# A change to a kernel

A Trainium2 kernel in Tile for eight cores. Each change is traced through the code before it is run; then its result is given, and at the end why.

## The inputs

From the reference program:

~~~python
D_MODEL = 2048
BATCH = 1
SEQ = 256
DEPTH = 1
CHUNK = 64
MIX_WIDTH = D_MODEL
CONV_CH = MIX_WIDTH // 2
SSM_CH = MIX_WIDTH - CONV_CH
CONV_WIDTH = 31
SSM_GROUP_WIDTH = 16
SSM_GROUPS = SSM_CH // SSM_GROUP_WIDTH
SSM_STATE = 64
IN_COLS = 2 * CONV_CH + 2 * SSM_CH
N_GROUPS = 4
EXPERTS_PER_GROUP = 8
TOP_K = 2
D_EXPERT = 512
EPS = 1e-6
kernel_name = 'hymba_conformer_s5_hmoe_trunk'
~~~

The reference program's inputs, by name, type and shape, before any split over the cores:

~~~text
x: bfloat16 [1, 256, 2048]
c: bfloat16 [1, 2048]
w_ada: bfloat16 [1, 2048, 12288]
b_ada: bfloat16 [1, 12288]
norm1_g: bfloat16 [1, 2048]
w_in: bfloat16 [1, 2048, 4096]
conv_w: bfloat16 [1, 31, 1024]
conv_b: bfloat16 [1, 1024]
conv_ln_g: bfloat16 [1, 1024]
conv_ln_b: bfloat16 [1, 1024]
ssm_a_re: bfloat16 [1, 64, 64]
ssm_a_im: bfloat16 [1, 64, 64]
ssm_b_re: bfloat16 [1, 64, 64, 16]
ssm_b_im: bfloat16 [1, 64, 64, 16]
ssm_c_re: bfloat16 [1, 64, 16, 64]
ssm_c_im: bfloat16 [1, 64, 16, 64]
ssm_d: bfloat16 [1, 1024]
ssm_log_dt: bfloat16 [1, 64]
out_norm_conv_g: bfloat16 [1, 1024]
out_norm_ssm_g: bfloat16 [1, 1024]
w_out: bfloat16 [1, 2048, 2048]
norm2_g: bfloat16 [1, 2048]
router_group_w: bfloat16 [1, 2048, 4]
router_group_b: bfloat16 [1, 4]
router_expert_w: bfloat16 [1, 4, 2048, 8]
router_expert_b: bfloat16 [1, 4, 8]
exp_w_gate: bfloat16 [1, 4, 8, 2048, 512]
exp_w_up: bfloat16 [1, 4, 8, 2048, 512]
exp_w_down: bfloat16 [1, 4, 8, 512, 2048]
final_norm_g: bfloat16 [2048]
~~~

## The kernel

This version passes the check below. Parts that the changes do not touch are left out, as marked.

~~~python
import numpy as np
import ml_dtypes
import concourse.bass as bass
import concourse.tile as tile
from concourse import mybir
BF = mybir.dt.bfloat16
F32 = mybir.dt.float32
ALU = mybir.AluOpType
AF = mybir.ActivationFunctionType
AX = mybir.AxisListType
RG = [list(range(8))]
ALL8 = ("core_a", "core_b", "hbm")
EPS = 1e-6
MAGIC = 12582912.0
HOOK = None
def input_shard_spec():
    return {
        "conv_w": (None, None, ALL8),
        "conv_b": (None, ALL8),
        "conv_ln_g": (None, ALL8),
        "conv_ln_b": (None, ALL8),
        "ssm_a_re": (None, ALL8, None),
# ... lines 23 to 35 left out
def _const_table():
    q = np.arange(128)
    ident = np.eye(128)
    upper = (q[:, None] < q[None, :]).astype(np.float32)
    ones = np.ones((128, 128))
    same_i = (q[:, None] % 16 == q[None, :] % 16).astype(np.float32)
    gmask = ((q[:, None] // 64) == ((q[None, :] % 32) // 16)).astype(np.float32)
    iota = np.tile(np.arange(256)[None, :], (128, 1))
    e2 = np.zeros((128, 128))
    e2[64:80] = (q[:16, None] // 2) == (q[None, :] // 16)
    e8 = np.zeros((128, 128))
    e8[64:72] = q[:8, None] == (q[None, :] // 16)
    return np.concatenate(
        [ident, upper, ones, same_i, gmask, e2, e8, iota], axis=1
    ).astype(ml_dtypes.bfloat16)
def kernel(tc, ins, outs):
    nc = tc.nc
    V, S, T, G, SP = nc.vector, nc.scalar, nc.tensor, nc.gpsimd, nc.sync
    pid = nc.partition_id()
    out = outs[0]
    def dump(name, ap):
        if HOOK is not None:
            HOOK(nc, name, ap)
    stream = []
    def wload(o, i, depth=3):
        d = SP.dma_start(out=o, in_=i)
        if len(stream) >= depth:
            tc.add_manual_dep(
                d.ins,
                stream[-depth].ins.name,
                mybir.DependencyInfo(mybir.DependencyClass.Sync, mybir.DependencyReason.DATA),
                reason="stream window",
            )
        stream.append(d)
        return d
    with (
        tc.tile_pool(name="big", bufs=1) as big,
        tc.tile_pool(name="mo", bufs=1) as mo,
        tc.tile_pool(name="mid", bufs=1) as mid,
        tc.tile_pool(name="ps", bufs=1, space=bass.MemoryType.PSUM) as pp,
    ):
        K1 = 1024
        where = {}
        def put(pool, base, items):
            off = base
            for nm, kb in items:
                where[nm] = (pool, int(off))
                off += int(kb * 1024)
            return off
        put(big, 96.25 * K1, [("tab", 8), ("magT", 4), ("pa", 4), ("pb", 4), ("pc", 4), ("pd", 4), ("st1", 2), ("BT", 1), ("bb", 0.75)])
        where["bm1"] = (big, int(122 * K1))
        put(big, 80 * K1, [("g2row", 1)])
        put(big, 72 * K1, [("rre", 4), ("rim", 4)])
        for a, b in (("rnd", "pa"), ("junk", "pb"), ("diag", "pc"), ("q1", "pa"), ("q2", "pb"), ("q3", "pc"), ("q4", "pd"), ("bm0", "pd")):
            where[a] = where[b]
        put(mo, 0, [("wo", 8), ("Y", 16), ("XG", 8), ("LG", 2.5), ("dg", 8)])
        where["ypart"] = where["wo"]
        where["xg"] = where["dg"]
        put(mo, 8 * K1, [("sgm0", 2), ("sgm1", 2), ("hm0", 1), ("hm1", 1), ("hmT", 2), ("yE0", 2), ("yE1", 2), ("Sel", 1), ("SelW", 1), ("SWT", 1)])
        end = put(mo, 42.5 * K1, [("zp", 1.25), ("zz", 2), ("u", 1), ("gt", 1), ("sgt", 1), ("valB", 1), ("th", 1), ("yv", 1), ("gt2", 1), ("ys4", 1), ("yc2", 1), ("yhs", 1), ("yhc", 1), ("vr", 2)])
        end = max(end, put(mo, 42.5 * K1, [("xoT", 1), ("t1", 2), ("t2", 2), ("x1T", 2), ("x1gT", 2), ("sqx", 2), ("x1t", 2)]))
        end = max(end, put(mo, 42.5 * K1, [("ysl", 8), ("O", 8)]))
        end = put(mo, end, [("x1F", 2)])
        put(mo, 34.5 * K1, [("rB0", 1), ("rB1", 1), ("rb0", 1), ("rb1", 1), ("x1gb", 1), ("x1gt", 1)])
        where["stq1"] = where["th"]
        where["stq0"] = where["valB"]
        where["x2"] = where["sgm0"]
        where["sq2"] = where["sgm1"]
        where["of"] = where["hm0"]
        def at(shape, dt, name):
            pool, off = where[name]
            return pool.tile(shape, dt, name=name, offset=off)
        def bank(i, shape, dt=F32, name=None):
            return pp.tile(shape, dt, tag=f"bank{i}", name=name or f"bank{i}")
        sched = tc.manual_schedule(engines={mybir.EngineType.PE, mybir.EngineType.DVE, mybir.EngineType.Activation, mybir.EngineType.Pool, mybir.EngineType.SP})
        sched.__enter__()
        ct = mid.tile([46, 128], BF, name="ct")
        SP.dma_start(out=ct[0:16, :], in_=ins["c"][0].rearrange("(k p) -> k p", p=128))
        cst_d = nc.inline_tensor(_const_table(), name="cst_table")
        cst = mid.tile([128, 7 * 128 + 256], BF, name="cst")
        SP.dma_start(out=cst[:], in_=cst_d[:, :])
        ident, upper, ones, same_i, gmask, e2, e8 = [cst[:, 128 * i : 128 * (i + 1)] for i in range(7)]
        iota = cst[:, 896:1152]
        b6 = ins["b_ada"][0].rearrange("(m d) -> m d", m=6)
        ada6 = ins["w_ada"][0].rearrange("(k p) (m d) -> p k m d", p=128, m=6)
        def load_ada(m, kb):
            t = big.tile([128, 16, 256], BF, name=f"wada{m}", offset=int(kb * K1))
            for hh in range(2):
                wload(t[:, 8 * hh : 8 * hh + 8, :], ada6[:, 8 * hh : 8 * hh + 8, m, bass.ds(pid * 256, 256)])
            return t
        rta = mid.tile([8, 128], BF, name="rta")
        rt = mid.tile([37, 128], BF, name="rt")
        ldr = mid.tile([1, 8], BF, name="ldr")
        bts = mid.tile([128, 2, 4, 16], BF, name="bts")
        cts = mid.tile([128, 2, 2, 64], BF, name="cts")
        fr = mid.tile([72, 2, 256], BF, name="fr")
        RWb = mid.tile([128, 2, 36], BF, name="RWb")
        brow = mid.tile([1, 36], BF, name="brow")
        xo = mid.tile([128, 2, 256], BF, name="xo")
        xt = big.tile([128, 2, 2048], BF, name="xt", offset=64 * K1)
# ... lines 136 to 151 left out
        small += [
            (xo[:], xs[:, :, bass.ds(pid * 256, 256)]),
            (fr[64:72, 0, :], ins["final_norm_g"][:].rearrange("(r c) -> r c", r=8)),
            (fr[64:72, 1, :], b6[5].rearrange("(r c) -> r c", r=8)),
            (RWb[:, :, 0:4], ins["router_group_w"][0, bass.ds(pid * 256, 256), :].rearrange("(b p) g -> p b g", p=128)),
        ]
        for g in range(4):
            small.append((RWb[:, :, 4 + 8 * g : 12 + 8 * g], ins["router_expert_w"][0, g, bass.ds(pid * 256, 256), :].rearrange("(b p) e -> p b e", p=128)))
        small += [
            (brow[:, 0:4], ins["router_group_b"][:, :]),
            (brow[:, 4:36], ins["router_expert_b"][:, :, :].rearrange("o g e -> o (g e)")),
        ]
        def some_small(n):
            for o, i in small[:n]:
                SP.dma_start(out=o, in_=i)
            del small[:n]
        for b in range(2):
            wload(xt[:, b, :], xs[:, b, :])
        wada = [load_ada(0, 16)]
# ... lines 171 to 173 left out
        win = big.tile([128, 16, 3, 128], BF, name="win", offset=0)
        win3 = big.tile([128, 16, 128], BF, name="win3", offset=64 * K1)
# ... lines 176 to 182 left out
        wo = at([128, 16, 256], BF, "wo")
# ... lines 184 to 187 left out
        nhalf = mid.tile([128, 1], F32, name="nhalf")
        G.memset(nhalf[:], -0.5)
        def rsq(o, i):
            G.tensor_tensor(o, i, nhalf[:].to_broadcast([128, i.shape[-1]]), ALU.pow)
        identf = mid.tile([128, 128], F32, name="identf")
        V.tensor_copy(identf[:], ident)
        onesf = mid.tile([128, 128], F32, name="onesf")
        V.memset(onesf[:], 1.0)
        samef = mid.tile([128, 128], F32, name="samef")
        V.tensor_copy(samef[:], same_i)
        e2f = mid.tile([80, 128], F32, name="e2f")
        V.tensor_copy(e2f[64:80, :], e2[64:80, :])
        ev1 = mid.tile([128, 8, 4], F32, name="ev1")
        EV = mid.tile([128, 512], F32, name="EV")
        ev2 = EV[0:8, :]
        evq = EV[32:40, :].rearrange("r (i t) -> r i t", i=2)
        evg2 = EV[64:80, 0:256]
        evk = EV[96:104, 0:36]
        evsh = mid.tile([128, 8, 2], F32, name="evsh")
        Y = at([128, 2, 8, 512], BF, "Y")
        XG = at([128, 8, 512], BF, "XG")
        LG = at([128, 8, 74], F32, "LG")
        x1F = at([128, 2, 256], F32, "x1F")
        cctx = tc.collective(
            replica_groups=RG,
            shared_outs=[ev1[:], ev2, evsh[:], evg2, evk, evq, Y[:], XG[:], LG[:], x1F[:]],
            sems=8,
        )
        cc = cctx.__enter__()
        def bcast(sem, pairs, acquire, **kw):
            inc = 0
            for o, i, pat in pairs:
                inc += cc.remote_dma_broadcast_einops(o, i, remote_sem=cc.sems[sem], repeat=pat, **kw)
            cc.wait_inc(cc.sems[sem], inc, acquire=acquire)
        psc = bank(7, [128, 16], BF, "psc")
        T.transpose(psc[:], ct[0:16, :], ident[0:16, 0:16])
        cT = mid.tile([128, 46], F32, name="cT")
        V.tensor_copy(cT[:, 0:16], psc[:])
        th16 = mid.tile([128, 16], F32, name="th16")
# ... lines 227 to 229 left out
        chl = mid.tile([128, 16, 2], BF, name="chl")
        V.tensor_copy(chl[:, :, 0], th16[:])
        V.tensor_sub(chl[:, :, 1], th16[:], chl[:, :, 0])
        def colmods(ps, m):
            for b in range(2):
                for k in range(16):
                    T.matmul(ps[:, b, :], wada[m][:, k, 128 * b : 128 * b + 128], chl[:, k, :], start=k == 0, stop=k == 15)
        mods = mid.tile([128, 5, 2], F32, name="mods")
        psq = bank(7, [128, 8], BF, "psq")
        T.transpose(psq[:], rta[:], ident[0:8, 0:8])
        pra = mid.tile([128, 8], F32, name="pra")
        V.tensor_copy(pra[:], psq[:])
        psl = bank(7, [128, 8], F32, "psl")
        T.matmul(psl[:], ones[0:1, :], ldr[:], start=True, stop=True)
        sm = mid.tile([128, 24, 4], F32, name="sm")
        ldt, dtv, lr, li, mag, f0, cs, sn, nr, ni, den, fre, fim, t0, t1, t2 = [sm[:, i, :] for i in range(16)]
# ... lines 246 to 263 left out
        bcol = cT[:, 16:28].rearrange("p (b m) -> p m b", b=2)
        n2g = cT[:, 44:46]
        magT = at([128, 4, 256], F32, "magT")
# ... lines 267 to 269 left out
        ssx = mid.tile([128, 2], F32, name="ssx")
# ... lines 271 to 273 left out
        tab = at([128, 2, 4, 256], F32, "tab")
# ... lines 275 to 281 left out
        xT = big.tile([128, 16, 256], BF, name="xT", offset=72 * K1)
# ... lines 283 to 289 left out
        S.activation(cosT, sinT, AF.Sin, scale=3.1415925)
        S.activation(sinT, sinT, AF.Sin, scale=6.283185)
        S.activation(cosT, cosT, AF.Square)
        warm = mid.tile([128, 1], F32, name="warm")
# ... lines 294 to 317 left out
        bb = at([128, 3, 4, 16], F32, "bb")
        def fb(ap):
            return ap.unsqueeze(2).to_broadcast([128, 4, 16])
        G.tensor_tensor(bb[:, 0], bts[:, 0], fb(fre), ALU.mult)
# ... lines 322 to 328 left out
        rb = mid.tile([128, 256], F32, name="rb")
        V.tensor_copy(rb[:], psr[:])
        V.tensor_copy(cts[:, :, 1, :], cts[:, :, 0, :])
        CT = mid.tile([128, 3, 128], F32, name="CT")
# ... lines 333 to 342 left out
        pr_ = mid.tile([128, 37], F32, name="pr_")
        V.tensor_copy(pr_[:], psrt[:])
        dg = at([128, 31, 128], BF, "dg")
        prh = mid.tile([128, 31], F32, name="prh")
        V.tensor_scalar(prh[:], pr_[:, 0:31], 0.5, None, ALU.mult)
        zp = at([128, 2, 286], BF, "zp")
        V.memset(zp[:, :, 0:30], 0.0)
        gsc = mid.tile([128, 2], F32, name="gsc")
        V.tensor_scalar(gsc[:, 0:1], pr_[:, 34:35], 0.5, None, ALU.mult)
        V.tensor_scalar(gsc[:, 1:2], pr_[:, 35:36], 0.25, None, ALU.mult)
        gs = mid.tile([128, 16], F32, name="gs")
# ... lines 354 to 356 left out
        hT = big.tile([128, 16, 2, 258], BF, name="hT", offset=80 * K1)
# ... lines 358 to 360 left out
        psp = [bank(i, [128, 257], F32, f"psp{i}") for i in range(4)]
        def pmm(f, k):
            for a in range(2):
                T.matmul(psp[f][:], (win3[:, k, :] if f == 3 else win[:, k, f, :]), hT[:, k, a, 0:257], start=k == 0 and a == 0, stop=k == 15 and a == 1)
# ... lines 365 to 369 left out
        bp = mid.tile([128, 4], F32, name="bp")
        gm4 = gmask.rearrange("p (b g h) -> p b g h", b=4, g=2)
        bm2 = [at([128, 4, 2, 16], F32, f"bm{i}") for i in range(2)]
        BT = at([128, 2, 128], F32, "BT")
# ... lines 374 to 380 left out
        for k in range(16, 31):
            S.activation(dg[:, k, :], ident, AF.Copy, scale=prh[:, k : k + 1])
        def pbias(f, scale=None):
            if scale is None:
                V.tensor_copy(bp[:, f : f + 1], psp[f][:, 256:257])
            else:
                V.tensor_scalar(bp[:, f : f + 1], psp[f][:, 256:257], scale, None, ALU.mult)
            return bp[:, f : f + 1]
# ... lines 389 to 401 left out
        pa = at([128, 1024], F32, "pa")
        pb = at([128, 1024], F32, "pb")
        pc_ = at([128, 1024], F32, "pc")
        pd = at([128, 1024], F32, "pd")
        def prod(b):
            cl = slice(256 * b, 256 * b + 256)
            br, bi = bu[b][:, 0, :], bu[b][:, 1, :]
            V.tensor_tensor(pa[:, cl], cosT[:, cl], br, ALU.mult)
            V.tensor_tensor(pb[:, cl], sinT[:, cl], bi, ALU.mult)
            G.tensor_tensor(pa[:, cl], pa[:, cl], pb[:, cl], ALU.add)
            V.tensor_tensor(pc_[:, cl], cosT[:, cl], bi, ALU.mult)
            V.tensor_tensor(pd[:, cl], sinT[:, cl], br, ALU.mult)
            G.tensor_tensor(pc_[:, cl], pc_[:, cl], pd[:, cl], ALU.subtract)
        prod(0)
        valB = at([128, 256], F32, "valB")
# ... lines 417 to 419 left out
        th = at([128, 256], F32, "th")
# ... lines 421 to 428 left out
        for k in range(31):
            for a in range(2):
                T.matmul(psz[:], dg[:, k, :], zp[:, a, k : k + 256], start=k == 0 and a == 0, stop=k == 30 and a == 1)
        for k in range(6, 16):
            pmm(3, k)
        psm3 = bank(4, [128, 3, 2, 2], F32, "psm3")
        for m in range(3):
            colmods(psm3[:, m], 2 + m)
        psg2 = bank(5, [2, 256], F32, "psg2")
        for k in range(16):
            T.matmul(psg2[:], chl[:, k, :], wada[5][:, k, :], start=k == 0, stop=k == 15)
        xoT = at([128, 2, 256], BF, "xoT")
        psx = bank(6, [128, 2, 2, 128], BF, "psx")
        for c in range(2):
            for b in range(2):
                T.transpose(psx[:, c, b, :], xo[:, b, 128 * c : 128 * c + 128], ident)
        S.copy(xoT[:], psx[:].rearrange("p c b t -> p c (b t)"))
        zz = at([128, 2, 256], F32, "zz")
        S.activation(zz[:, 0, :], psz[:], AF.Identity, bias=pr_[:, 31:32])
        S.activation(zz[:, 1, :], psz[:], AF.Square, bias=pr_[:, 31:32])
        dump("zc", zz[:, 0, :])
        pss = bank(2, [1, 512], F32, "pss")
        T.matmul(pss[:], onesf[:, 0:1], zz[:].rearrange("p a t -> p (a t)"), start=True, stop=True)
        st1 = at([1, 512], F32, "st1")
        S.copy(st1[:], pss[:])
        bcast(1, [(ev2, st1[:], "R p f -> S (R p) f")], [ev2])
        g2row = at([2, 256], F32, "g2row")
        S.copy(g2row[:], psg2[:])
# ... lines 457 to 466 left out
        sgt = at([128, 256], F32, "sgt")
        V.tensor_tensor(sgt[:], psp[3][:, 0:256], rb[:], ALU.mult)
        S.activation(sgt[:], sgt[:], AF.Tanh, scale=0.5, bias=pbias(3, 0.5))
        psy = bank(1, [128, 256], F32, "psy")
        for n, (i, j) in enumerate(((0, 0), (1, 2), (2, 1), (3, 1))):
            for b in range(4):
                sl = slice(32 * b, 32 * b + 32)
                T.matmul(psy[sl, :], CT[:, j, sl], q[i][:, 256 * b : 256 * b + 256], start=n == 0, stop=n == 3, tile_position=(0, 32 * b))
        def row_stats(ps, lhs_rows, n, base):
            for j in range(n):
                T.matmul(ps[:, j : j + 1], lhs_rows[:, 128 * j : 128 * j + 128], onesf[base : base + 8, 0:1], start=True, stop=True, tile_position=(base, 0))
        def spread(ps, dgt, vals, n):
            V.tensor_tensor(dgt[:], identf[:].unsqueeze(1).to_broadcast([128, n, 128]), vals.unsqueeze(2).to_broadcast([128, n, 128]), ALU.mult)
            T.matmul(ps[:], onesf[:], dgt[:].rearrange("p a t -> p (a t)"), start=True, stop=True)
        psn1 = bank(2, [128, 4], F32, "psn1")
        row_stats(psn1, ev2, 4, 0)
        ms = mid.tile([128, 4], F32, name="ms")
        msq = mid.tile([128, 2], F32, name="msq")
        V.tensor_scalar(ms[:], psn1[:], 1.0 / 1024, None, ALU.mult)
        V.tensor_mul(msq[:], ms[:, 0:2], ms[:, 0:2])
        V.scalar_tensor_tensor(msq[:], ms[:, 2:4], EPS, msq[:], ALU.add, ALU.subtract)
        rsq(ms[:, 2:4], msq[:])
        V.scalar_tensor_tensor(ms[:, 0:2], ms[:, 0:2], -1.0, ms[:, 2:4], ALU.mult, ALU.mult)
        yv = at([128, 256], F32, "yv")
        V.scalar_tensor_tensor(yv[:], u[:], pr_[:, 36:37], psy[:], ALU.mult, ALU.add)
        dump("yv", yv[:])
        gt = at([128, 256], F32, "gt")
        V.tensor_tensor(gt[:], yv[:], yv[:], ALU.mult)
        V.tensor_scalar(gt[:], gt[:], 0.044715, 1.0, ALU.mult, ALU.add)
        V.tensor_tensor(gt[:], gt[:], yv[:], ALU.mult)
        S.activation(gt[:], gt[:], AF.Tanh, scale=0.7978845608028654)
        dgm = at([128, 4, 128], F32, "vr")
        psB = bank(2, [128, 512], F32, "psB")
        spread(psB, dgm, ms[:], 4)
        V.tensor_tensor(mods[:, 2:5], psm3[:, :, :, 0], bcol[:, 2:5], ALU.add)
        V.tensor_tensor(mods[:, 2:5], mods[:, 2:5], psm3[:, :, :, 1], ALU.add)
        gate1, sh2, sc2 = [mods[:, 2 + i, :] for i in range(3)]
        V.scalar_tensor_tensor(gt[:], gt[:], 1.0, yv[:], ALU.add, ALU.mult)
        ys4 = at([128, 256], F32, "ys4")
        V.scalar_tensor_tensor(ys4[:], sgt[:], 1.0, gt[:], ALU.add, ALU.mult)
        dump("ys", ys4[:])
        def send_half(i, y, hlname, sqname, sem):
            hl = at([128, 2, 256], BF, hlname)
            sq = at([128, 256], F32, sqname)
            S.activation(hl[:, 0, :], y[:], AF.Copy, scale=gsc[:, i : i + 1])
            V.scalar_tensor_tensor(hl[:, 1, :], y[:], gsc[:, i : i + 1], hl[:, 0, :], ALU.mult, ALU.subtract)
            S.activation(sq[:], y[:], AF.Square, scale=(0.5, 0.25)[i])
            ps = bank(7, [1, 256], F32, "psq2")
            T.matmul(ps[:], onesf[:, 0:1], sq[:], start=True, stop=True)
            st = at([1, 256], F32, f"stq{i}")
            V.tensor_copy(st[:], ps[:])
            bcast(
                sem,
                [(Y[:, i], hl[:].rearrange("p a t -> p (a t)"), "R p f -> S p R f"), (evq[:, i, :], st[:], "R p f -> S (R p) f")],
                [Y[:, i], evq[:, i, :]],
            )
        send_half(1, ys4, "yhs", "gt2", 2)
        V.tensor_tensor(zz[:, 0, :], zz[:, 0, :], psB[:, 256:512], ALU.mult)
        V.tensor_tensor(zz[:, 0, :], zz[:, 0, :], psB[:, 0:256], ALU.add)
        V.tensor_scalar(zz[:, 0, :], zz[:, 0, :], pr_[:, 32:33], pr_[:, 33:34], ALU.mult, ALU.add)
        S.activation(zz[:, 1, :], zz[:, 0, :], AF.Tanh, scale=0.5)
        yc2 = at([128, 256], F32, "yc2")
        V.scalar_tensor_tensor(yc2[:], zz[:, 1, :], 1.0, zz[:, 0, :], ALU.add, ALU.mult)
        dump("yc", yc2[:])
        send_half(0, yc2, "yhc", "gt2", 3)
        g2c = mid.tile([128, 2], F32, name="g2c")
        V.scalar_tensor_tensor(g2c[:], sc2, 1.0, n2g, ALU.add, ALU.mult)
        RWf = mid.tile([128, 2, 36], F32, name="RWf")
        V.tensor_copy(RWf[:], RWb[:])
        psk = bank(5, [1, 36], F32, "psk")
        for c in range(2):
            T.matmul(psk[:], sh2[:, c : c + 1], RWf[:, c, :], start=c == 0, stop=c == 1)
        krow = mid.tile([1, 36], F32, name="krow")
        V.scalar_tensor_tensor(krow[:], brow[:], 0.125, psk[:], ALU.mult, ALU.add)
        bcast(
            4,
            [
                (evsh[:], sh2, "R p f -> S p R f"),
                (evg2, g2row[:], "R p f -> S (R p) f"),
                (evk, krow[:], "R p f -> S (R p) f"),
            ],
            [evsh[:], evg2, evk],
        )
        t12 = [None, None]
        def out_half(i):
            psn2 = bank(6, [128, 2], F32, "psn2")
            row_stats(psn2, EV[32:40, 256 * i : 256 * i + 256], 2, 32)
            rc = mid.tile([128, 2], F32, name=f"rc{i}")
            V.tensor_scalar(rc[:], psn2[:], 1.0 / 1024, EPS, ALU.mult, ALU.add)
            rsq(rc[:], rc[:])
            psB2 = bank(4 + i, [128, 256], F32, "psB2")
            dgr = at([128, 2, 128], F32, f"rB{i}")
            spread(psB2, dgr, rc[:], 2)
            rB = at([128, 256], F32, f"rb{i}")
            S.copy(rB[:], psB2[:])
            acc = bank(2 + i, [128, 2, 256], F32, "acc")
            for c in range(2):
                for k in range(8):
                    for a in range(2):
                        T.matmul(acc[:, c, :], wo[:, 8 * i + k, 128 * c : 128 * c + 128], Y[:, i, k, 256 * a : 256 * a + 256], start=k == 0 and a == 0, stop=k == 7 and a == 1)
            t12[i] = at([128, 2, 256], F32, "t2" if i else "t1")
            V.tensor_tensor(t12[i][:], acc[:], rB[:].unsqueeze(1).to_broadcast([128, 2, 256]), ALU.mult)
        out_half(1)
        psf = bank(0, [128, 2, 256], F32, "psf")
        T.matmul(psf[:].rearrange("p m c -> p (m c)"), e8[64:72, :], fr[64:72].rearrange("r m c -> r (m c)"), start=True, stop=False, tile_position=(64, 0))
        T.matmul(psf[:, 1, :], e2f[64:80, :], evg2, start=False, stop=True, tile_position=(64, 0))
        gfg2 = mid.tile([128, 2, 256], F32, name="gfg2")
        S.copy(gfg2[:], psf[:])
        gfF, gate2F = gfg2[:, 0, :], gfg2[:, 1, :]
        psk2 = bank(0, [128, 36], F32, "psk2")
        T.matmul(psk2[:], onesf[96:104, :], evk, start=True, stop=True, tile_position=(96, 0))
        kB = mid.tile([128, 36], F32, name="kB")
        V.tensor_copy(kB[:], psk2[:])
        out_half(0)
        V.tensor_tensor(t12[0][:], t12[0][:], t12[1][:], ALU.add)
        x1T = at([128, 2, 256], F32, "x1T")
        sqx = at([128, 2, 256], BF, "sqx")
        x1gl = at([128, 2, 256], BF, "x1gT")
        x1gb = at([128, 2, 256], BF, "x1gb")
        for c in range(2):
            V.scalar_tensor_tensor(x1T[:, c, :], t12[0][:, c, :], gate1[:, c : c + 1], xoT[:, c, :], ALU.mult, ALU.add)
            S.activation(x1gb[:, c, :], x1T[:, c, :], AF.Copy, scale=g2c[:, c : c + 1])
            V.scalar_tensor_tensor(x1gl[:, c, :], x1T[:, c, :], g2c[:, c : c + 1], x1gb[:, c, :], ALU.mult, ALU.subtract)
        S.activation(sqx[:], x1T[:], AF.Square)
        dump("x1T", x1T[:])
# ... lines 592 to 600 left out
        lgo = mid.tile([128, 74], F32, name="lgo")
# ... lines 602 to 607 left out
        x1gt = at([128, 512], BF, "x1gt")
        S.copy(x1gt[:], psxg[:].rearrange("p b c t -> p (b c t)"))
        bcast(6, [(XG[:], x1gt[:], "R p f -> S p R f")], [XG[:]])
        psx1 = bank(6, [128, 2, 2, 128], F32, "psx1")
        for b in range(2):
            for c in range(2):
                T.transpose(psx1[:, b, c, :], x1T[:, c, 128 * b : 128 * b + 128], identf[:])
        x1t = at([128, 512], F32, "x1t")
        S.copy(x1t[:], psx1[:].rearrange("p b c t -> p (b c t)"))
        inc = cc.remote_dma_broadcast_einops(x1F[:].rearrange("p b c -> p (b c)"), x1t[:], remote_sem=cc.sems[7], rearrange="R (S i) f -> S (R i) f", sizes={"i": 16})
        cc.wait_inc(cc.sems[7], inc, acquire=[x1F[:]])
        cctx.__exit__(None, None, None)
        dump("x1F", x1F[:])
        wg, wu = {}, {}
        def load_gu(src, g, slot, nm):
            t = big.tile([128, 16, 512], BF, name=nm, offset=16 * K1 * slot)
            sv = src[0, g, 0].rearrange("(k p) f -> p k f", p=128)
            for qq in range(4):
                wload(t[:, 4 * qq : 4 * qq + 4, :], sv[:, 4 * qq : 4 * qq + 4, :])
            return t
# ... lines 628 to 635 left out
        lgs = mid.tile([128, 2, 37], F32, name="lgs")
        V.tensor_reduce(out=lgs[:].rearrange("p b e -> p (b e)"), in_=LG[:].rearrange("p r f -> p f r"), axis=AX.X, op=ALU.add)
        rs2 = mid.tile([128, 2], F32, name="rs2")
        V.tensor_scalar(rs2[:], lgs[:, :, 36], 1.0 / 2048, EPS, ALU.mult, ALU.add)
        rsq(rs2[:], rs2[:])
        lg = mid.tile([128, 2, 36], F32, name="lg")
# ... lines 642 to 644 left out
        sc = mid.tile([128, 2, 64], F32, name="sc")
        desc = mid.tile([128, 8], F32, name="desc")
        V.tensor_scalar(desc[:], iota[:, 0:8], -1.0, 9.0, ALU.mult, ALU.add)
        def first_max(v, n, mx, eq, key):
            V.tensor_reduce(out=mx, in_=v, axis=AX.X, op=ALU.max)
            V.tensor_tensor(eq, v, mx.to_broadcast([128, 2, n]), ALU.is_equal)
            V.tensor_tensor(eq, eq, desc[:, 0:n].unsqueeze(1).to_broadcast([128, 2, n]), ALU.mult)
            V.tensor_reduce(out=key, in_=eq, axis=AX.X, op=ALU.max)
            V.tensor_tensor(eq, eq, key.to_broadcast([128, 2, n]), ALU.is_equal)
# ... lines 654 to 660 left out
        V.tensor_reduce(out=gsum, in_=gexp, axis=AX.X, op=ALU.add)
        me = mid.tile([128, 2, 4, 8], F32, name="me")
        for b in range(2):
            V.tensor_tensor(me[:, b], lg[:, b, 4:36].rearrange("p (g e) -> p g e", g=4), gone[:, b].unsqueeze(2).to_broadcast([128, 4, 8]), ALU.mult)
        V.tensor_reduce(out=esel, in_=me[:].rearrange("p b g e -> p b e g"), axis=AX.X, op=ALU.add)
# ... lines 666 to 679 left out
        cw = mid.tile([128, 2, 4], F32, name="cw")
        mk = mid.tile([128, 2, 4], F32, name="mk")
        mkr = mid.tile([128, 2, 4], F32, name="mkr")
        mkb = mid.tile([128, 2, 4], BF, name="mkb")
# ... lines 684 to 687 left out
        NS = 64
# ... lines 689 to 692 left out
        pos = mid.tile([128, 2, 4], F32, name="pos")
# ... lines 694 to 702 left out
        xg = at([128, 16, 4 * NS], BF, "xg")
        XGv = XG[:].rearrange("p r (b c) -> p r b c", b=2)
        for k2i in range(8):
            pg = bank(k2i % 4, [128, 2, 4 * NS], F32, "pg")
            for kk in range(2):
                for b in range(2):
                    T.matmul(pg[:, kk, :], XGv[:, k2i, b, 128 * kk : 128 * kk + 128], Sel[:, b].rearrange("p g s -> p (g s)"), start=b == 0, stop=b == 1)
            V.tensor_scalar(xg[:, 2 * k2i, :], pg[:, 0, :], evsh[:, k2i, 0:1], None, ALU.add)
            S.activation(xg[:, 2 * k2i + 1, :], pg[:, 1, :], AF.Identity, bias=evsh[:, k2i, 1:2])
# ... lines 712 to 715 left out
        SWT = at([128, 2, 2, 128], BF, "SWT")
# ... lines 717 to 743 left out
        ysl = at([128, 8, 2, 256], BF, "ysl")
        O = at([128, 2, 2048], BF, "O")
        wdv = ins["exp_w_down"][0, :, 0].rearrange("g (k p) c -> p g k c", p=128)
        wd = []
        for j in range(4):
            t = big.tile([128, 4, 4, 512], BF, name=f"wd{j}", offset=16 * K1 * j)
# ... lines 750 to 754 left out
        for j in range(4):
# ... lines 756 to 774 left out
            for b in range(2):
# ... lines 776 to 784 left out
                )
            cc.wait_inc(cc.sems[j], inc, acquire=[ysl[32 * j : 32 * j + 32]])
        pyf = bank(4, [128, 2, 256], F32, "pyf")
        for r in range(8):
# ... lines 789 to 791 left out
        ss3 = mid.tile([128, 2], F32, name="ss3")
# ... lines 793 to 798 left out
        rs3 = mid.tile([128, 2], F32, name="rs3")
# ... lines 800 to 809 left out
        S.dma_start(out=ov[:, 1, :], in_=O[:, 1, :])
        sched.__exit__(None, None, None)
~~~

## The check

Each version is built for the chip and then run in the instruction-level simulator with its race detector on. The run must end, and the outputs must be finite and agree with the reference within bounds. A version can fail by a data race, a semaphore race, a deadlock, NaN or inf, wrong values, a read of memory that it has not written, or a refusal by the build. The simulator fills memory that was never written with NaN and refuses most reads of bytes that still belong to an earlier tile. Tile gives a tile its slot at its first write; tiles of one tag take their slots in the order in which the code first writes them, while other ready work may be reordered; a deadlock over slots is found when the kernel is built. The race detector takes semaphore waits and drains, with what follows from them, as order. Queue order serves between TensorE's matmuls and transposes, except in the row-tile case below; on another engine it does not order a compute instruction's write after an earlier compute instruction's read, whatever the distance. It also counts as data races, when nothing orders them, two engines on one PSUM bank and 32-partition quadrant, reads included; two matmuls from different row tiles of one tiling mode into one bank and quadrant; and two Pool instructions in which different Q7 cores both read or both write the same 16 partitions, the cores being counted from each operand's start partition. A wait on an engine's compute instruction covers its earlier compute instructions. Most reads of SBUF or PSUM bytes last written under another tensor's name are refused, padding included.

## Change 1, to the kernel above

~~~diff
--- before.py
+++ after.py
@@ -41,12 +41,10 @@
     same_i = (q[:, None] % 16 == q[None, :] % 16).astype(np.float32)
     gmask = ((q[:, None] // 64) == ((q[None, :] % 32) // 16)).astype(np.float32)
     iota = np.tile(np.arange(256)[None, :], (128, 1))
-    e2 = np.zeros((128, 128))
-    e2[64:80] = (q[:16, None] // 2) == (q[None, :] // 16)
     e8 = np.zeros((128, 128))
     e8[64:72] = q[:8, None] == (q[None, :] // 16)
     return np.concatenate(
-        [ident, upper, ones, same_i, gmask, e2, e8, iota], axis=1
+        [ident, upper, ones, same_i, gmask, e8, iota], axis=1
     ).astype(ml_dtypes.bfloat16)
 def kernel(tc, ins, outs):
     nc = tc.nc
@@ -82,23 +80,20 @@
                 where[nm] = (pool, int(off))
                 off += int(kb * 1024)
             return off
-        put(big, 96.25 * K1, [("tab", 8), ("magT", 4), ("pa", 4), ("pb", 4), ("pc", 4), ("pd", 4), ("st1", 2), ("BT", 1), ("bb", 0.75)])
+        put(big, 96.25 * K1, [("tab", 8), ("magT", 4), ("pa", 4), ("pb", 4), ("pc", 4), ("pd", 4), ("BT", 1), ("bb", 0.75)])
         where["bm1"] = (big, int(122 * K1))
-        put(big, 80 * K1, [("g2row", 1)])
         put(big, 72 * K1, [("rre", 4), ("rim", 4)])
         for a, b in (("rnd", "pa"), ("junk", "pb"), ("diag", "pc"), ("q1", "pa"), ("q2", "pb"), ("q3", "pc"), ("q4", "pd"), ("bm0", "pd")):
             where[a] = where[b]
-        put(mo, 0, [("wo", 8), ("Y", 16), ("XG", 8), ("LG", 2.5), ("dg", 8)])
+        put(mo, 0, [("wo", 8), ("Y", 16.25), ("XG", 8), ("LG", 2.5), ("dg", 8)])
         where["ypart"] = where["wo"]
         where["xg"] = where["dg"]
         put(mo, 8 * K1, [("sgm0", 2), ("sgm1", 2), ("hm0", 1), ("hm1", 1), ("hmT", 2), ("yE0", 2), ("yE1", 2), ("Sel", 1), ("SelW", 1), ("SWT", 1)])
-        end = put(mo, 42.5 * K1, [("zp", 1.25), ("zz", 2), ("u", 1), ("gt", 1), ("sgt", 1), ("valB", 1), ("th", 1), ("yv", 1), ("gt2", 1), ("ys4", 1), ("yc2", 1), ("yhs", 1), ("yhc", 1), ("vr", 2)])
-        end = max(end, put(mo, 42.5 * K1, [("xoT", 1), ("t1", 2), ("t2", 2), ("x1T", 2), ("x1gT", 2), ("sqx", 2), ("x1t", 2)]))
-        end = max(end, put(mo, 42.5 * K1, [("ysl", 8), ("O", 8)]))
+        end = put(mo, 42.75 * K1, [("zp", 1.25), ("zz", 2), ("u", 1), ("gt", 1), ("sgt", 1), ("valB", 1), ("th", 1), ("yv", 1), ("gt2", 1), ("ys4", 1), ("yc2", 1), ("yhs", 1.125), ("yhc", 1.125), ("vr", 2)])
+        end = max(end, put(mo, 42.75 * K1, [("xoT", 1), ("t1", 2), ("t2", 2), ("x1T", 2), ("x1gT", 2), ("sqx", 2), ("x1t", 2)]))
+        end = max(end, put(mo, 42.75 * K1, [("ysl", 8), ("O", 8)]))
         end = put(mo, end, [("x1F", 2)])
-        put(mo, 34.5 * K1, [("rB0", 1), ("rB1", 1), ("rb0", 1), ("rb1", 1), ("x1gb", 1), ("x1gt", 1)])
-        where["stq1"] = where["th"]
-        where["stq0"] = where["valB"]
+        put(mo, 34.75 * K1, [("rB0", 1), ("rB1", 1), ("rg0", 2), ("rg1", 2), ("x1gb", 1), ("x1gt", 1)])
         where["x2"] = where["sgm0"]
         where["sq2"] = where["sgm1"]
         where["of"] = where["hm0"]
@@ -112,10 +107,10 @@
         ct = mid.tile([46, 128], BF, name="ct")
         SP.dma_start(out=ct[0:16, :], in_=ins["c"][0].rearrange("(k p) -> k p", p=128))
         cst_d = nc.inline_tensor(_const_table(), name="cst_table")
-        cst = mid.tile([128, 7 * 128 + 256], BF, name="cst")
+        cst = mid.tile([128, 6 * 128 + 256], BF, name="cst")
         SP.dma_start(out=cst[:], in_=cst_d[:, :])
-        ident, upper, ones, same_i, gmask, e2, e8 = [cst[:, 128 * i : 128 * (i + 1)] for i in range(7)]
-        iota = cst[:, 896:1152]
+        ident, upper, ones, same_i, gmask, e8 = [cst[:, 128 * i : 128 * (i + 1)] for i in range(6)]
+        iota = cst[:, 768:1024]
         b6 = ins["b_ada"][0].rearrange("(m d) -> m d", m=6)
         ada6 = ins["w_ada"][0].rearrange("(k p) (m d) -> p k m d", p=128, m=6)
         def load_ada(m, kb):
@@ -128,9 +123,9 @@
         ldr = mid.tile([1, 8], BF, name="ldr")
         bts = mid.tile([128, 2, 4, 16], BF, name="bts")
         cts = mid.tile([128, 2, 2, 64], BF, name="cts")
-        fr = mid.tile([72, 2, 256], BF, name="fr")
+        fr = mid.tile([72, 256], BF, name="fr")
         RWb = mid.tile([128, 2, 36], BF, name="RWb")
-        brow = mid.tile([1, 36], BF, name="brow")
+        brc = mid.tile([36, 1], BF, name="brc")
         xo = mid.tile([128, 2, 256], BF, name="xo")
         xt = big.tile([128, 2, 2048], BF, name="xt", offset=64 * K1)
         xs = ins["x"][0].rearrange("(b p) d -> p b d", p=128)
@@ -151,15 +146,14 @@
             small.append((rt[31 + i : 32 + i, :], ins[nm][:, :]))
         small += [
             (xo[:], xs[:, :, bass.ds(pid * 256, 256)]),
-            (fr[64:72, 0, :], ins["final_norm_g"][:].rearrange("(r c) -> r c", r=8)),
-            (fr[64:72, 1, :], b6[5].rearrange("(r c) -> r c", r=8)),
+            (fr[64:72, :], ins["final_norm_g"][:].rearrange("(r c) -> r c", r=8)),
             (RWb[:, :, 0:4], ins["router_group_w"][0, bass.ds(pid * 256, 256), :].rearrange("(b p) g -> p b g", p=128)),
         ]
         for g in range(4):
             small.append((RWb[:, :, 4 + 8 * g : 12 + 8 * g], ins["router_expert_w"][0, g, bass.ds(pid * 256, 256), :].rearrange("(b p) e -> p b e", p=128)))
         small += [
-            (brow[:, 0:4], ins["router_group_b"][:, :]),
-            (brow[:, 4:36], ins["router_expert_b"][:, :, :].rearrange("o g e -> o (g e)")),
+            (brc[0:4, :], ins["router_group_b"][:, :].rearrange("o g -> g o")),
+            (brc[4:36, :], ins["router_expert_b"][:, :, :].rearrange("o g e -> (g e) o")),
         ]
         def some_small(n):
             for o, i in small[:n]:
@@ -195,22 +189,16 @@
         V.memset(onesf[:], 1.0)
         samef = mid.tile([128, 128], F32, name="samef")
         V.tensor_copy(samef[:], same_i)
-        e2f = mid.tile([80, 128], F32, name="e2f")
-        V.tensor_copy(e2f[64:80, :], e2[64:80, :])
         ev1 = mid.tile([128, 8, 4], F32, name="ev1")
-        EV = mid.tile([128, 512], F32, name="EV")
-        ev2 = EV[0:8, :]
-        evq = EV[32:40, :].rearrange("r (i t) -> r i t", i=2)
-        evg2 = EV[64:80, 0:256]
-        evk = EV[96:104, 0:36]
-        evsh = mid.tile([128, 8, 2], F32, name="evsh")
-        Y = at([128, 2, 8, 512], BF, "Y")
+        ev2 = mid.tile([128, 8, 4], F32, name="ev2")
+        ev4 = mid.tile([128, 8, 5], F32, name="ev4")
+        Y = at([128, 2, 8, 516], BF, "Y")
         XG = at([128, 8, 512], BF, "XG")
         LG = at([128, 8, 74], F32, "LG")
         x1F = at([128, 2, 256], F32, "x1F")
         cctx = tc.collective(
             replica_groups=RG,
-            shared_outs=[ev1[:], ev2, evsh[:], evg2, evk, evq, Y[:], XG[:], LG[:], x1F[:]],
+            shared_outs=[ev1[:], ev2[:], ev4[:], Y[:], XG[:], LG[:], x1F[:]],
             sems=8,
         )
         cc = cctx.__enter__()
@@ -234,7 +222,7 @@
             for b in range(2):
                 for k in range(16):
                     T.matmul(ps[:, b, :], wada[m][:, k, 128 * b : 128 * b + 128], chl[:, k, :], start=k == 0, stop=k == 15)
-        mods = mid.tile([128, 5, 2], F32, name="mods")
+        mods = mid.tile([128, 6, 2], F32, name="mods")
         psq = bank(7, [128, 8], BF, "psq")
         T.transpose(psq[:], rta[:], ident[0:8, 0:8])
         pra = mid.tile([128, 8], F32, name="pra")
@@ -429,31 +417,12 @@
         for k in range(31):
             for a in range(2):
                 T.matmul(psz[:], dg[:, k, :], zp[:, a, k : k + 256], start=k == 0 and a == 0, stop=k == 30 and a == 1)
-        for k in range(6, 16):
+        for k in range(6, 11):
             pmm(3, k)
-        psm3 = bank(4, [128, 3, 2, 2], F32, "psm3")
-        for m in range(3):
-            colmods(psm3[:, m], 2 + m)
-        psg2 = bank(5, [2, 256], F32, "psg2")
-        for k in range(16):
-            T.matmul(psg2[:], chl[:, k, :], wada[5][:, k, :], start=k == 0, stop=k == 15)
-        xoT = at([128, 2, 256], BF, "xoT")
-        psx = bank(6, [128, 2, 2, 128], BF, "psx")
-        for c in range(2):
-            for b in range(2):
-                T.transpose(psx[:, c, b, :], xo[:, b, 128 * c : 128 * c + 128], ident)
-        S.copy(xoT[:], psx[:].rearrange("p c b t -> p c (b t)"))
         zz = at([128, 2, 256], F32, "zz")
         S.activation(zz[:, 0, :], psz[:], AF.Identity, bias=pr_[:, 31:32])
         S.activation(zz[:, 1, :], psz[:], AF.Square, bias=pr_[:, 31:32])
         dump("zc", zz[:, 0, :])
-        pss = bank(2, [1, 512], F32, "pss")
-        T.matmul(pss[:], onesf[:, 0:1], zz[:].rearrange("p a t -> p (a t)"), start=True, stop=True)
-        st1 = at([1, 512], F32, "st1")
-        S.copy(st1[:], pss[:])
-        bcast(1, [(ev2, st1[:], "R p f -> S (R p) f")], [ev2])
-        g2row = at([2, 256], F32, "g2row")
-        S.copy(g2row[:], psg2[:])
         rre = at([128, 1024], F32, "rre")
         rim = at([128, 1024], F32, "rim")
         mgf = magT[:].rearrange("p b t -> p (b t)")
@@ -464,29 +433,42 @@
         G.tensor_tensor(q[2][:], sinT, rre[:], ALU.mult)
         V.tensor_tensor(q[1][:], sinT, rim[:], ALU.mult)
         V.tensor_tensor(q[3][:], cosT, rim[:], ALU.mult)
+        pss = bank(1, [128, 4], F32, "pss")
+        for i in range(2):
+            for b in range(2):
+                T.matmul(pss[:, 2 * i + b : 2 * i + b + 1], zz[:, i, 128 * b : 128 * b + 128], onesf[:, 0:1], start=True, stop=True)
+        st1 = mid.tile([128, 4], F32, name="st1")
+        S.copy(st1[:], pss[:])
+        bcast(1, [(ev2[:], st1[:], "R p f -> S p R f")], [ev2[:]])
+        for k in range(11, 16):
+            pmm(3, k)
         sgt = at([128, 256], F32, "sgt")
         V.tensor_tensor(sgt[:], psp[3][:, 0:256], rb[:], ALU.mult)
         S.activation(sgt[:], sgt[:], AF.Tanh, scale=0.5, bias=pbias(3, 0.5))
-        psy = bank(1, [128, 256], F32, "psy")
+        psm4 = bank(6, [128, 4, 2, 2], F32, "psm4")
+        for m in range(4):
+            colmods(psm4[:, m], 2 + m)
+        psy = bank(4, [128, 256], F32, "psy")
         for n, (i, j) in enumerate(((0, 0), (1, 2), (2, 1), (3, 1))):
             for b in range(4):
                 sl = slice(32 * b, 32 * b + 32)
                 T.matmul(psy[sl, :], CT[:, j, sl], q[i][:, 256 * b : 256 * b + 256], start=n == 0, stop=n == 3, tile_position=(0, 32 * b))
-        def row_stats(ps, lhs_rows, n, base):
-            for j in range(n):
-                T.matmul(ps[:, j : j + 1], lhs_rows[:, 128 * j : 128 * j + 128], onesf[base : base + 8, 0:1], start=True, stop=True, tile_position=(base, 0))
+        xoT = at([128, 2, 256], BF, "xoT")
+        psx = bank(6, [128, 2, 2, 128], BF, "psx")
+        for c in range(2):
+            for b in range(2):
+                T.transpose(psx[:, c, b, :], xo[:, b, 128 * c : 128 * c + 128], ident)
+        S.copy(xoT[:], psx[:].rearrange("p c b t -> p c (b t)"))
         def spread(ps, dgt, vals, n):
             V.tensor_tensor(dgt[:], identf[:].unsqueeze(1).to_broadcast([128, n, 128]), vals.unsqueeze(2).to_broadcast([128, n, 128]), ALU.mult)
             T.matmul(ps[:], onesf[:], dgt[:].rearrange("p a t -> p (a t)"), start=True, stop=True)
-        psn1 = bank(2, [128, 4], F32, "psn1")
-        row_stats(psn1, ev2, 4, 0)
         ms = mid.tile([128, 4], F32, name="ms")
         msq = mid.tile([128, 2], F32, name="msq")
-        V.tensor_scalar(ms[:], psn1[:], 1.0 / 1024, None, ALU.mult)
+        V.tensor_reduce(out=ms[:], in_=ev2[:].rearrange("p r f -> p f r"), axis=AX.X, op=ALU.add)
+        V.tensor_scalar(ms[:], ms[:], 1.0 / 1024, None, ALU.mult)
         V.tensor_mul(msq[:], ms[:, 0:2], ms[:, 0:2])
         V.scalar_tensor_tensor(msq[:], ms[:, 2:4], EPS, msq[:], ALU.add, ALU.subtract)
         rsq(ms[:, 2:4], msq[:])
-        V.scalar_tensor_tensor(ms[:, 0:2], ms[:, 0:2], -1.0, ms[:, 2:4], ALU.mult, ALU.mult)
         yv = at([128, 256], F32, "yv")
         V.scalar_tensor_tensor(yv[:], u[:], pr_[:, 36:37], psy[:], ALU.mult, ALU.add)
         dump("yv", yv[:])
@@ -495,32 +477,41 @@
         V.tensor_scalar(gt[:], gt[:], 0.044715, 1.0, ALU.mult, ALU.add)
         V.tensor_tensor(gt[:], gt[:], yv[:], ALU.mult)
         S.activation(gt[:], gt[:], AF.Tanh, scale=0.7978845608028654)
+        V.scalar_tensor_tensor(ms[:, 0:2], ms[:, 0:2], -1.0, ms[:, 2:4], ALU.mult, ALU.mult)
         dgm = at([128, 4, 128], F32, "vr")
-        psB = bank(2, [128, 512], F32, "psB")
+        psB = bank(5, [128, 512], F32, "psB")
         spread(psB, dgm, ms[:], 4)
-        V.tensor_tensor(mods[:, 2:5], psm3[:, :, :, 0], bcol[:, 2:5], ALU.add)
-        V.tensor_tensor(mods[:, 2:5], mods[:, 2:5], psm3[:, :, :, 1], ALU.add)
-        gate1, sh2, sc2 = [mods[:, 2 + i, :] for i in range(3)]
+        V.tensor_tensor(mods[:, 2:6], psm4[:, :, :, 0], bcol[:, 2:6], ALU.add)
+        V.tensor_tensor(mods[:, 2:6], mods[:, 2:6], psm4[:, :, :, 1], ALU.add)
+        gate1, sh2, sc2, gate2 = [mods[:, 2 + i, :] for i in range(4)]
+        g2c = mid.tile([128, 2], F32, name="g2c")
+        V.scalar_tensor_tensor(g2c[:], sc2, 1.0, n2g, ALU.add, ALU.mult)
+        RWf = mid.tile([128, 2, 36], F32, name="RWf")
+        V.tensor_copy(RWf[:], RWb[:])
+        pay = mid.tile([128, 5], F32, name="pay")
+        V.memset(pay[:], 0.0)
+        V.tensor_copy(pay[:, 0:2], sh2)
+        V.tensor_copy(pay[:, 2:4], gate2)
         V.scalar_tensor_tensor(gt[:], gt[:], 1.0, yv[:], ALU.add, ALU.mult)
         ys4 = at([128, 256], F32, "ys4")
         V.scalar_tensor_tensor(ys4[:], sgt[:], 1.0, gt[:], ALU.add, ALU.mult)
         dump("ys", ys4[:])
         def send_half(i, y, hlname, sqname, sem):
-            hl = at([128, 2, 256], BF, hlname)
+            hl = at([128, 516], BF, hlname)
             sq = at([128, 256], F32, sqname)
-            S.activation(hl[:, 0, :], y[:], AF.Copy, scale=gsc[:, i : i + 1])
-            V.scalar_tensor_tensor(hl[:, 1, :], y[:], gsc[:, i : i + 1], hl[:, 0, :], ALU.mult, ALU.subtract)
+            S.activation(hl[:, 0:256], y[:], AF.Copy, scale=gsc[:, i : i + 1])
             S.activation(sq[:], y[:], AF.Square, scale=(0.5, 0.25)[i])
-            ps = bank(7, [1, 256], F32, "psq2")
-            T.matmul(ps[:], onesf[:, 0:1], sq[:], start=True, stop=True)
-            st = at([1, 256], F32, f"stq{i}")
-            V.tensor_copy(st[:], ps[:])
-            bcast(
-                sem,
-                [(Y[:, i], hl[:].rearrange("p a t -> p (a t)"), "R p f -> S p R f"), (evq[:, i, :], st[:], "R p f -> S (R p) f")],
-                [Y[:, i], evq[:, i, :]],
-            )
+            V.scalar_tensor_tensor(hl[:, 256:512], y[:], gsc[:, i : i + 1], hl[:, 0:256], ALU.mult, ALU.subtract)
+            ps = bank(7, [128, 2], F32, "psq2")
+            for b in range(2):
+                T.matmul(ps[:, b : b + 1], sq[:, 128 * b : 128 * b + 128], onesf[:, 0:1], start=True, stop=True)
+            V.tensor_copy(hl[:, 512:516].bitcast(F32), ps[:])
+            bcast(sem, [(Y[:, i], hl[:], "R p f -> S p R f")], [Y[:, i]])
         send_half(1, ys4, "yhs", "gt2", 2)
+        psk = bank(6, [36, 1], F32, "psk")
+        for c in range(2):
+            T.matmul(psk[:], RWf[:, c, :], sh2[:, c : c + 1], start=c == 0, stop=c == 1)
+        V.tensor_copy(pay[0:36, 4:5], psk[:])
         V.tensor_tensor(zz[:, 0, :], zz[:, 0, :], psB[:, 256:512], ALU.mult)
         V.tensor_tensor(zz[:, 0, :], zz[:, 0, :], psB[:, 0:256], ALU.add)
         V.tensor_scalar(zz[:, 0, :], zz[:, 0, :], pr_[:, 32:33], pr_[:, 33:34], ALU.mult, ALU.add)
@@ -528,63 +519,45 @@
         yc2 = at([128, 256], F32, "yc2")
         V.scalar_tensor_tensor(yc2[:], zz[:, 1, :], 1.0, zz[:, 0, :], ALU.add, ALU.mult)
         dump("yc", yc2[:])
-        send_half(0, yc2, "yhc", "gt2", 3)
-        g2c = mid.tile([128, 2], F32, name="g2c")
-        V.scalar_tensor_tensor(g2c[:], sc2, 1.0, n2g, ALU.add, ALU.mult)
-        RWf = mid.tile([128, 2, 36], F32, name="RWf")
-        V.tensor_copy(RWf[:], RWb[:])
-        psk = bank(5, [1, 36], F32, "psk")
-        for c in range(2):
-            T.matmul(psk[:], sh2[:, c : c + 1], RWf[:, c, :], start=c == 0, stop=c == 1)
-        krow = mid.tile([1, 36], F32, name="krow")
-        V.scalar_tensor_tensor(krow[:], brow[:], 0.125, psk[:], ALU.mult, ALU.add)
-        bcast(
-            4,
-            [
-                (evsh[:], sh2, "R p f -> S p R f"),
-                (evg2, g2row[:], "R p f -> S (R p) f"),
-                (evk, krow[:], "R p f -> S (R p) f"),
-            ],
-            [evsh[:], evg2, evk],
-        )
-        t12 = [None, None]
-        def out_half(i):
-            psn2 = bank(6, [128, 2], F32, "psn2")
-            row_stats(psn2, EV[32:40, 256 * i : 256 * i + 256], 2, 32)
-            rc = mid.tile([128, 2], F32, name=f"rc{i}")
-            V.tensor_scalar(rc[:], psn2[:], 1.0 / 1024, EPS, ALU.mult, ALU.add)
-            rsq(rc[:], rc[:])
-            psB2 = bank(4 + i, [128, 256], F32, "psB2")
+        send_half(0, yc2, "yhc", "zz", 3)
+        bcast(4, [(ev4[:], pay[:], "R p f -> S p R f")], [ev4[:]])
+        rg = [None, None]
+        acc = [None, None]
+        def half_scale(i):
+            sums = mid.tile([128, 2], F32, name=f"sums{i}")
+            V.tensor_reduce(out=sums[:], in_=Y[:, i, :, 512:516].bitcast(F32).rearrange("p r b -> p b r"), axis=AX.X, op=ALU.add)
+            V.tensor_scalar(sums[:], sums[:], 1.0 / 1024, EPS, ALU.mult, ALU.add)
+            rsq(sums[:], sums[:])
+            psB2 = bank(i, [128, 256], F32, "psB2")
             dgr = at([128, 2, 128], F32, f"rB{i}")
-            spread(psB2, dgr, rc[:], 2)
-            rB = at([128, 256], F32, f"rb{i}")
-            S.copy(rB[:], psB2[:])
-            acc = bank(2 + i, [128, 2, 256], F32, "acc")
+            spread(psB2, dgr, sums[:], 2)
+            rg[i] = at([128, 2, 256], F32, f"rg{i}")
             for c in range(2):
+                S.activation(rg[i][:, c, :], psB2[:], AF.Copy, scale=gate1[:, c : c + 1])
+        def half_mm(i, c):
+            if c == 0:
+                acc[i] = bank(2 + i, [128, 2, 256], F32, "acc")
+            for _ in range(1):
                 for k in range(8):
                     for a in range(2):
-                        T.matmul(acc[:, c, :], wo[:, 8 * i + k, 128 * c : 128 * c + 128], Y[:, i, k, 256 * a : 256 * a + 256], start=k == 0 and a == 0, stop=k == 7 and a == 1)
-            t12[i] = at([128, 2, 256], F32, "t2" if i else "t1")
-            V.tensor_tensor(t12[i][:], acc[:], rB[:].unsqueeze(1).to_broadcast([128, 2, 256]), ALU.mult)
-        out_half(1)
-        psf = bank(0, [128, 2, 256], F32, "psf")
-        T.matmul(psf[:].rearrange("p m c -> p (m c)"), e8[64:72, :], fr[64:72].rearrange("r m c -> r (m c)"), start=True, stop=False, tile_position=(64, 0))
-        T.matmul(psf[:, 1, :], e2f[64:80, :], evg2, start=False, stop=True, tile_position=(64, 0))
-        gfg2 = mid.tile([128, 2, 256], F32, name="gfg2")
-        S.copy(gfg2[:], psf[:])
-        gfF, gate2F = gfg2[:, 0, :], gfg2[:, 1, :]
-        psk2 = bank(0, [128, 36], F32, "psk2")
-        T.matmul(psk2[:], onesf[96:104, :], evk, start=True, stop=True, tile_position=(96, 0))
-        kB = mid.tile([128, 36], F32, name="kB")
-        V.tensor_copy(kB[:], psk2[:])
-        out_half(0)
-        V.tensor_tensor(t12[0][:], t12[0][:], t12[1][:], ALU.add)
+                        T.matmul(acc[i][:, c, :], wo[:, 8 * i + k, 128 * c : 128 * c + 128], Y[:, i, k, 256 * a : 256 * a + 256], start=k == 0 and a == 0, stop=k == 7 and a == 1)
+        half_mm(1, 0)
+        half_scale(1)
+        half_mm(1, 1)
+        base = at([128, 2, 256], F32, "t2")
+        V.tensor_tensor(base[:], acc[1][:], rg[1][:], ALU.mult)
+        V.tensor_tensor(base[:], base[:], xoT[:], ALU.add)
+        half_mm(0, 0)
+        half_scale(0)
+        half_mm(0, 1)
         x1T = at([128, 2, 256], F32, "x1T")
+        for c in range(2):
+            V.tensor_tensor(x1T[:, c, :], acc[0][:, c, :], rg[0][:, c, :], ALU.mult)
+            V.tensor_tensor(x1T[:, c, :], x1T[:, c, :], base[:, c, :], ALU.add)
         sqx = at([128, 2, 256], BF, "sqx")
         x1gl = at([128, 2, 256], BF, "x1gT")
         x1gb = at([128, 2, 256], BF, "x1gb")
         for c in range(2):
-            V.scalar_tensor_tensor(x1T[:, c, :], t12[0][:, c, :], gate1[:, c : c + 1], xoT[:, c, :], ALU.mult, ALU.add)
             S.activation(x1gb[:, c, :], x1T[:, c, :], AF.Copy, scale=g2c[:, c : c + 1])
             V.scalar_tensor_tensor(x1gl[:, c, :], x1T[:, c, :], g2c[:, c : c + 1], x1gb[:, c, :], ALU.mult, ALU.subtract)
         S.activation(sqx[:], x1T[:], AF.Square)
@@ -608,6 +581,24 @@
         x1gt = at([128, 512], BF, "x1gt")
         S.copy(x1gt[:], psxg[:].rearrange("p b c t -> p (b c t)"))
         bcast(6, [(XG[:], x1gt[:], "R p f -> S p R f")], [XG[:]])
+        psf = bank(7, [128, 2, 256], F32, "psf")
+        T.matmul(psf[:, 0, :], e8[64:72, :], fr[64:72], start=True, stop=True, tile_position=(64, 0))
+        gex = mid.tile([128, 8, 16], F32, name="gex")
+        for b in range(2):
+            V.tensor_copy(gex[:], ev4[:, :, 2 + b : 3 + b].to_broadcast([128, 8, 16]))
+            T.matmul(psf[:, 1, 128 * b : 128 * b + 128], gex[:].rearrange("p r i -> p (r i)"), identf[:], start=True, stop=True)
+        gfg2 = mid.tile([128, 2, 256], F32, name="gfg2")
+        S.copy(gfg2[:], psf[:])
+        gfF, gate2F = gfg2[:, 0, :], gfg2[:, 1, :]
+        kc = mid.tile([36, 1], F32, name="kc")
+        V.tensor_reduce(out=kc[:], in_=ev4[0:36, :, 4], axis=AX.X, op=ALU.add)
+        V.tensor_add(kc[:], kc[:], brc[:])
+        kd = mid.tile([36, 36], F32, name="kd")
+        V.tensor_scalar(kd[:], identf[0:36, 0:36], kc[:], None, ALU.mult)
+        psk2 = bank(7, [128, 36], F32, "psk2")
+        T.matmul(psk2[:], onesf[0:36, :], kd[:], start=True, stop=True)
+        kB = mid.tile([128, 36], F32, name="kB")
+        V.tensor_copy(kB[:], psk2[:])
         psx1 = bank(6, [128, 2, 2, 128], F32, "psx1")
         for b in range(2):
             for c in range(2):
@@ -707,8 +698,8 @@
             for kk in range(2):
                 for b in range(2):
                     T.matmul(pg[:, kk, :], XGv[:, k2i, b, 128 * kk : 128 * kk + 128], Sel[:, b].rearrange("p g s -> p (g s)"), start=b == 0, stop=b == 1)
-            V.tensor_scalar(xg[:, 2 * k2i, :], pg[:, 0, :], evsh[:, k2i, 0:1], None, ALU.add)
-            S.activation(xg[:, 2 * k2i + 1, :], pg[:, 1, :], AF.Identity, bias=evsh[:, k2i, 1:2])
+            V.tensor_scalar(xg[:, 2 * k2i, :], pg[:, 0, :], ev4[:, k2i, 0:1], None, ALU.add)
+            S.activation(xg[:, 2 * k2i + 1, :], pg[:, 1, :], AF.Identity, bias=ev4[:, k2i, 1:2])
         psS = bank(6, [128, 2, 2, 128], BF, "psS")
         for pr in range(2):
             for b in range(2):
~~~

### Trace

1. Hunks in order.
 - `_const_table` and `cst` lose `e2`; `iota` moves to columns 768:1024.
 - Offsets: `st1` and `g2row` leave `big`; `Y` grows to 16.25 KiB, later `mo` entries shift, `rg0/rg1` replace `rb0/rb1`.
 - `fr` becomes [72,256]; `brow` becomes the column `brc`.
 - `EV` and `evsh` give way to `ev2` [128,8,4], `ev4` [128,8,5] and `Y` rows of 516; `mods` gets six entries.
 - `pmm(3,·)` is split. `pss` goes to bank 1, `psm4` to 6, `psy` to 4, `psB` to 5.
 - `send_half` appends two fp32 sums to `hl`; semaphore 4 carries `pay`.
 - `out_half` becomes `half_scale`/`half_mm`, with psB2 in banks 0/1 and acc in 2/3.
 - `psf` and `psk2` move to bank 7 after broadcast 6; `ev4` supplies the expert biases.

2. Table. Six 128-wide blocks plus 256 give 1024 columns, the new `cst` width. `e8` is block 5 and `iota` starts at 768. The only printed reader of `e2` was `e2f`, now removed.

3. `mo` offsets. wo 0–8, Y 8–24.25, XG to 32.25, LG to 34.75, dg to 42.75. Y needs 2·8·516·2 = 16512 bytes against 16640 reserved. The second use of the dg bytes is 1+1+2+2+1+1 = 8 KiB from 34.75, ending at 42.75. The third region starts there: zp 42.75–44, zz 44–46, u through yc2 46–55, yhs 55–56.125, yhc to 57.25, vr to 59.25. `hl` takes 1032 bytes of 1152. x1F sits at 59.25, past O's end at 58.75. Growth is half a KiB, while `mid` loses EV (2 KiB), e2f and a table block.

4. Reuse in that region. xoT (42.75–43.75) covers zp, whose last readers are the psz matmuls, earlier on TensorE. `base` uses t2 at 45.75–47.75, over the end of zz, all of u and most of gt; `base` consumes acc of Y[:,1] and is traced after all of those. The `sq` of half 0 takes the name "zz" at 44–45. Does it overwrite live zz? The last reader of zz is the `yc2` instruction, and the Square reads `yc2`, so the data already orders it. x1T at 47.75–49.75 does not touch `base`.

5. `big`: BT moves to 124.25–125.25 and bb to 126, after pd's end at 124.25. rre and rim (72–80) are now written before `colmods` reads wada[2..5]. Do those overlap? Only `load_ada(0, 16)` is printed; the other wada offsets are left out, so no fault can be shown. win3 (64–68) is still read by `pmm(3, 11..15)` and lies below rre.

6. LayerNorm statistics. With zz[:, i, 128b:…] stationary and a ones column moving, column 2i+b of `pss` holds per-token sums. Each column has start and stop; by the Trainium skill's PSUM page, `first_mm` clears bits and not data, so earlier columns remain. The reduce of `ev2` as "p f r" over the eight cores gives [sum b0, sum b1, sq b0, sq b1], as `ms[:, 0:2]` and `ms[:, 2:4]` expect. The sign step stays before `spread`.

7. Bank 6: psm4 is written by `colmods`, then `T.transpose(psx…)` on the same tag comes before the VectorE lines that read psm4. Is that a slot cycle? psx waits for the two `mods` instructions. Ahead of them on VectorE: the `ms` chain (ev2, and GpSimd's `rsq`), `yv` (psy, which TensorE issues before psx), the gt products, the sign step and the dgm product. The psB matmul sits behind psx, but its first VectorE reader, `zz[:, 0, :], psB[:, 256:512]`, comes after `mods`.

8. ScalarE in the same place: `S.copy(xoT…)` waits for psx, and the gt Tanh queues behind it. The VectorE consumer of that Tanh, `gt[:], 1.0, yv[:]`, is traced after both `mods` instructions. The chain is therefore VectorE mods → psx → xoT copy → Tanh → gt, with no return edge: a stall, and no cycle. psk takes bank 6 after the copy has read psx.

9. Other banks. psy in 4, psB in 5 and psB2 in 0/1 follow tenants whose printed reads are earlier (pss by `S.copy(st1)`). acc[1] in bank 3 follows psp[3], read for sgt and bp. Tenants inside left-out lines are not judged.

10. Modulation. psm4[:, m] takes m+2 = 2..5, and `bcol` has six m values. Whether rows for m = 5 are loaded into `ct` is in left-out lines. wada[5] was already read over all 16 k. gate2 no longer needs `b6[5]` through `fr`.

11. Half sums. `hl[:, 512:516].bitcast(F32)` starts at byte 1024 and holds two fp32; rows of Y are 1032 bytes, so every view is 4-byte aligned, as the skill's SBUF page requires. The sum is written by VectorE before the broadcast that reads all of `hl`. The matmul reads only a < 2, columns 0–511. Receive and reduce use the same [r, b] order.

12. Semaphores 1 to 4 each still get one broadcast round and one `wait_inc` with the summed increment. Semaphore 4 follows 3 on every core, and every core sends before it waits. `ev4` is acquired before gex, kc and the xg biases read it.

13. `pay`: memset, then columns 0:2, 2:4 and rows 0:36 of column 4. Rows 36–127 of column 4 are zero and not read. kc sums eight partial products and adds brc once, equal to the old eight additions of brow/8. kd is diagonal, so ones[36,128] gives kc on every partition.

14. `psf`: the first matmul is K = 8 at row 64, the next two K = 128, in one bank. Is that two row tiles of one mode? K = 128 uses the whole array, a different mode from a 32-row tile, so that race clause does not apply and TensorE order serves. Output row (r, i), column n is ev4[n, r, 2+b], which matches e8's partition//16 layout. gex is rewritten for b = 1 after a TensorE read, an ordering that Tile supplies.

15. Residual. `base` = acc1·rB1·gate1 + xo, and x1T adds acc0·rB0·gate1: the old formula distributed. Each VectorE instruction has one PSUM input, and all operands start at partition 0. `half_mm(i, 1)` clears only bits of the finished c = 0 half.

16. Weighing. No printed line gives a certain fault. The riskiest access is psx on bank 6 while psm4 is unread; it closes on `V.tensor_tensor(mods[:, 2:6], psm4[:, :, :, 0], …)`, which depends on nothing behind psx. A slot deadlock at build is the residual doubt, then the unseen wada offsets. The forecast is a pass.

Verdict before the run: it passes the check (chance of passing: 71 in 100).

### Result

The version produced NaN or inf.

~~~text
concourse.bass_interp.WorkerFailure: Worker process crashed during simulation: 1 (exit code 1), 6 (exit code 1), 7 (exit code 1), 8 (exit code 1)
Worker 1 raised bass_rust.NonfiniteError: yhs_971 has 1 nan elements, 0.0015140503875968993%
(The other workers' errors are in this exception's `raised`, and on stderr.)
~~~

## Trying a fix

`yhs` is the tile `hl` of `send_half(1, …)`, [128, 516] in bf16. That is 66048 elements, and one of them is the printed 0.001514 per cent, so the access judged covers the whole tile: the broadcast of `hl[:]`. Columns 512:516 hold two fp32 sums per partition, written through `bitcast(F32)`. Read as bf16, the low half of each sum is just mantissa bits. Bits 7 to 14 of it are all ones in about one value of 256, and a core has 256 such sums in this tile, so about one false NaN per core is expected; four workers crashed. The change set this off by letting the sums ride in `hl` and sending them as bf16. The transfer must name a dtype in which every word is finite. F32 does at both ends: a pair of finite bf16 takes its exponent from the upper one. `yhc` uses the same line.

~~~diff
--- before.py
+++ after.py
@@ -507,5 +507,5 @@
                 T.matmul(ps[:, b : b + 1], sq[:, 128 * b : 128 * b + 128], onesf[:, 0:1], start=True, stop=True)
             V.tensor_copy(hl[:, 512:516].bitcast(F32), ps[:])
-            bcast(sem, [(Y[:, i], hl[:], "R p f -> S p R f")], [Y[:, i]])
+            bcast(sem, [(Y[:, i].bitcast(F32), hl[:].bitcast(F32), "R p f -> S p R f")], [Y[:, i]])
         send_half(1, ys4, "yhs", "gt2", 2)
         psk = bank(6, [36, 1], F32, "psk")
~~~

Both ends become 258 fp32 words per row, 1032 bytes as before, at 4-byte starts, with no cast and the same semaphore count. The sums are then read as real fp32, and each bf16 pair is a finite word. The matmuls still read only columns 0 to 511 as bf16. The new risk is how the broadcast handles a bitcast destination; beyond it lie the later stages that the crash hid, bank 7 among them. Chance of passing: 80 in 100.

The patched version passed the check.

The run confirms that naming F32 at both ends of the push in `send_half` is enough; the patched version was not run on a chip. The same bytes reach the same places, so the patch only quiets the check. It adds no order and gives up no part of the change. The one line serves both `yhs` and `yhc`, and the printed code shows no other mixed payload. The run does not show which worker would have met a NaN in `yhc`.

## Why change 1 failed

The rule, read from the message and the run: finiteness is judged in the dtype that an access names, not in the tile's own. `hl` and `Y` are still allocated as bf16 in the patched version, and the push of the same bytes passes once it names F32.

Before the change the two kinds of data travelled apart: `hl` held only bf16 halves, and the sums went from the fp32 row `st` into the fp32 `evq`.

On a chip the push and the fp32 reduce use the same bits either way, and the matmuls read only columns 0 to 511, so only the checker objects.

The trace in hindsight. Step 11 failed. It quoted `hl[:, 512:516].bitcast(F32)` and closed on 4-byte alignment, the VectorE write before the broadcast and the matching [r, b] order, as if bytes sent intact could raise no complaint. It never asked in which dtype the broadcast reads those four columns. The printed code and check gave reason to ask: `hl = at([128, 516], BF, hlname)`, the whole `hl[:]` handed to `bcast`, `Y` also bf16, and NaN or inf named as a ground for failure. Over eight cores and two halves a NaN pattern was nearly certain.

Step 16 then ranked a slot deadlock and the unseen offsets as the residual doubts and named bank 6 as the riskiest access, without weighing the mixed-dtype payload, which was new in this change. Its forecast of a pass was wrong. The psx reasoning in steps 7 and 8 is not contradicted: the patch leaves that code untouched and the patched version passed. Step 15's conclusion is unaffected, though its phrase about one PSUM input should say at most one: the additions of `xoT` and `base` read no PSUM. Step 13 says that rows 36 to 127 of column 4 of `pay` are not read; that holds for the reduce into `kc`, but the broadcast of `pay[:]` reads them, so the memset is needed.

To carry over. When a change packs fp32 words into a bf16 tile through a bitcast, check in which dtype each later access sees those bytes: the low half of a sound fp32 value can be a bf16 NaN, and the simulator reports it.
